# A change to a kernel

A Trainium2 kernel in raw Bass. Each change is traced through the code before it is run; then its result is given, and at the end why.

## The inputs

From the reference program:

~~~python
D_MODEL = 1024
BATCH = 1
SEQ = 256
DEPTH = 2
HEAD_DIM = 64
ROPE_DIM = HEAD_DIM // 4
ROPE_THETA = 500000.0
NORM_EPS = 1e-6
NEG_INF = -1e30
FORCE_SCORE = 1e6
NSA_HEADS = 8
NSA_KV_GROUPS = 2
NSA_HPG = NSA_HEADS // NSA_KV_GROUPS
CMP_LEN = 32
CMP_STRIDE = 16
SLC_BLOCK = 64
SLC_TOPK = 16
WINDOW = 512
FOX_HEADS = 8
Q_BLOCK = 128
SLC_SUB = 32
NSA_Q = NSA_HEADS * HEAD_DIM
NSA_KV = NSA_KV_GROUPS * HEAD_DIM
NSA_GATES = 3 * NSA_HEADS
FOX_W = FOX_HEADS * HEAD_DIM
A_SPLITS = (NSA_Q, NSA_KV, NSA_KV, NSA_KV, NSA_KV, NSA_KV, NSA_KV, NSA_GATES, FOX_W, FOX_W, FOX_W, FOX_HEADS)
IN_A_WIDTH = sum(A_SPLITS)
MIX_A_WIDTH = NSA_Q + FOX_W
GLA_HEADS = 4
GLA_DK = D_MODEL // 2
GLA_DV = D_MODEL
GLA_DK_HEAD = GLA_DK // GLA_HEADS
GLA_DV_HEAD = GLA_DV // GLA_HEADS
GLA_RANK = 16
GLA_TAU = 16.0
GLA_CHUNK = 64
C_SPLITS = (GLA_DK, GLA_DK, GLA_DV, GLA_DV, GLA_RANK)
IN_C_WIDTH = sum(C_SPLITS)
D_FF = ((8 * D_MODEL // 3 + 127) // 128) * 128
N_EXPERTS = 8
TOP_K = 2
~~~

The reference program's inputs, by name, type and shape:

~~~text
x: float32 [1, 256, 1024]
a_norm: float32 [1, 1024]
a_w_in: float32 [1, 1024, 2848]
a_q_norm: float32 [1, 64]
a_k_norm: float32 [1, 64]
a_pe_k: float32 [1, 32, 64]
a_pe_v: float32 [1, 32, 64]
a_cmp_k_w1: float32 [1, 2048, 64]
a_cmp_k_w2: float32 [1, 64, 64]
a_cmp_v_w1: float32 [1, 2048, 64]
a_cmp_v_w2: float32 [1, 64, 64]
a_gate_bias: float32 [1, 24]
a_fox_q_norm: float32 [1, 64]
a_fox_k_norm: float32 [1, 64]
a_fox_f_bias: float32 [1, 8]
a_w_out: float32 [1, 1024, 1024]
f_norm: float32 [1, 1024]
f_w_gate: float32 [1, 1024, 2816]
f_w_up: float32 [1, 1024, 2816]
f_w_down: float32 [1, 2816, 1024]
c_norm: float32 [1, 1024]
c_w_in: float32 [1, 1024, 3088]
c_w_a2: float32 [1, 16, 512]
c_b_a: float32 [1, 512]
c_o_norm: float32 [1, 256]
c_w_out: float32 [1, 1024, 1024]
m_norm: float32 [1, 1024]
m_router: float32 [1, 1024, 8]
m_w_gate: float32 [1, 8, 1024, 2816]
m_w_up: float32 [1, 8, 1024, 2816]
m_w_down: float32 [1, 8, 2816, 1024]
~~~

## The kernel

This version passes the check below. Parts that the changes do not touch are left out, as marked.

~~~python
from contextlib import ExitStack
from itertools import product
import concourse.bass as bass
import numpy as np
from concourse import mybir
F32 = mybir.dt.float32
F32R = mybir.dt.float32r
BF16 = mybir.dt.bfloat16
I32 = mybir.dt.int32
U32 = mybir.dt.uint32
ALU = mybir.AluOpType
ACT = mybir.ActivationFunctionType
AX = mybir.AxisListType
P = 128
SEQ, DM = 256, 1024
NT = SEQ // P
NK = DM // P
HD = 64
# ... lines 19 to 24 left out
CH = 256
NCH = DFF // CH
BLK = 512
UB = 4
RAW = 8
SPLIT = 4
NE = 8
# ... lines 32 to 35 left out
GH = 4
NLEV = 7
RING = 3
A_IN_CG, C_IN_CG = 6, 6
# ... lines 40 to 43 left out
U_C_IN = U_FFN + NCH * CHUNK_UNITS
U_C_OUT = U_C_IN + C_IN_CG * NK // UB
U_MOE = U_C_OUT + 2 * NK // UB
# ... lines 47 to 52 left out
C_ID, C_TRI, C_ONES, C_IOTA, C_LEV = 0, 128, 256, 384, 512
# ... lines 54 to 58 left out
C_REP = C_HMASK + 8
C_FOLD = C_REP + 2 * P
C_TOK = C_FOLD + NE
C_END = C_TOK + NT
R_QN, R_KN, R_FQ, R_FK, R_ON, R_GB, R_FB, R_EPS = 0, 64, 128, 129, 256, 258, 282, 130
R_NORM = 290
R_BA = R_NORM + 4 * NK
R_ROUTER = R_BA + GH
R_A1 = R_ROUTER + NK * NE
R_PE = R_A1 + NK * 16
R_END = R_PE + 2 * 16
# ... lines 70 to 110 left out
def trunk(nc, x_d, w_d, const_d, mask_d, small_d, comp_d, wa2_d, row_d, out_d):
    ctx = ExitStack()
    with ctx:
# ... lines 114 to 126 left out
        sw = sb("sw", [P, 384], F32R)
        cst = sb("cst", [P, C_END])
        msk_bits = sb("msk_bits", [P, 512 + P], mybir.dt.uint16)
        msk = msk_bits[:, :].bitcast(BF16)
        sml = sb("sml", [P, R_END])
        wa2 = sb("wa2", [32, 512])
        ss = sb("ss", [P, NT])
        rstd = sb("rstd", [P, NT])
# ... lines 135 to 138 left out
        mxi = sb("mxi", [P, 2, 8], U32)
# ... lines 140 to 143 left out
        class Carve:
            def __init__(self):
                self.at = 0
            def __call__(self, n, dt=F32):
                a = arena[:, self.at:self.at + n]
# ... lines 149 to 158 stand in the diff
        iota = cst[:, C_IOTA:C_IOTA + P]
        mident = msk[:, 512:512 + P]
        bank = [ctx.enter_context(nc.psum_tensor(f"bank{i}", [P, 512], F32)) for i in range(8)]
        c0 = Carve()
        front = c0(A_IN_CG * NT * BLK)
        proj4 = front.rearrange("p (c t n) -> p c t n", c=A_IN_CG, t=NT)
        proj = [proj4[:, i, :, :] for i in (5, 0, 2, 3, 4, 1)]
        qT = c0(4 * SEQ).rearrange("p (r n) -> p r n", r=4)
        keyT = c0(2 * SEQ).rearrange("p (b n) -> p b n", b=2)
# ... lines 168 to 232 left out
        hact = sb("hact", [P, 2, CH])
        h2_hi = sb("h2_hi", [P, 2, CH], F32R)
        h2_lo = sb("h2_lo", [P, 2, CH], F32R)
        picks = sb("picks", [P, 4, DM])
        hng = sb("hng", [P, NT, DM])
        y_hi = sb("y_hi", [P, DM], F32R)
# ... lines 239 to 244 stand in the diff
        tokens_d = nc.dram_tensor("tokens", (SEQ, DM), F32, kind="Internal").ap()
        sums_d = nc.dram_tensor("sums", (Y_NONE + 1, DM), F32, kind="Internal").ap()
        norm_row, zero_row = picks[:, 3, :], picks[0:1, 2, :]
        at_rank = picks[:, 0, 0:4 * P].rearrange("p (i n) -> p i n", i=4)
# ... lines 249 to 254 left out
        lg = cf(16).rearrange("p (t n) -> p t n", t=2)
        mx = cf(16).rearrange("p (t n) -> p t n", t=2)
        idf = cf(16).rearrange("p (t n) -> p t n", t=2)
        ee = cf(2)
        w12 = cf(4).rearrange("p (t n) -> p t n", t=2)
        oh = cf(2 * 16).rearrange("p (w t n) -> p w t n", w=2, t=2)
        gate = cf(24).rearrange("p (t n) -> p t n", t=2)
        slot = cf(24).rearrange("p (t n) -> p t n", t=2)
        picked = cf(16).rearrange("p (t n) -> p t n", t=2)
        cur = cf(4).rearrange("p (w t) -> p w t", w=2)
# ... lines 265 to 269 left out
        which, pos, rank_of, fits, kept, w_kept = (cf(4) for _ in range(6))
        sums_at = cf(4).bitcast(I32)
        ids = cf(2 * 16).rearrange("p (w t n) -> p w t n", w=2, t=2)
        slot_token = cf(NE).bitcast(I32)
        token_id = cst[:, C_TOK:C_TOK + NT]
        NAMES = """x_in x_in1 ident_in gain_in small_in block_in0 block_in1 block_in2 pair_in block_hi block_lo const_in tile0 half_rows late_in w_hi w_lo units_used x_ready ss rstd root_diag roots_psum roots
            hT_psum hT_hi hT sw_hi sw_lo
            dve_chain act_chain pool_chain
            y_hi xg_hi h2_hi m_h2_hi proj kc_psum kc blk hid hid_in tanh gelu cmp2
            cmp2_sb kcmp_ss kcmp_sqrt kcmp kcmpT_psum kcmpT vrep vbd squares head_ss head_sqrt head_done gate_z
# ... lines 280 to 288 stand in the diff
            return sum(NT * NK if j in GAINED else NT * 2 for j in range(g))
        def gain_col(g, k):
            return R_ON + k % 2 if g == 4 else R_NORM + NK * GAINED[g] + k
        def turned_at(g, t, k):
# ... lines 293 to 295 left out
        def in_psum(g, t, half):
            return 4 * g + (2 * half + t if g in HALF_MAJOR else 2 * t + half) + 1
# ... lines 298 to 326 left out
        def _(sp):
# ... lines 328 to 332 left out
            sp.dma_start(cst[:, C_ID:C_ID + P], const_d[:, C_ID:C_ID + P]).then_inc(S["ident_in"], 16)
            sp.dma_start(sml[:, R_NORM:R_NORM + 4 * NK], small_d[:, R_NORM:R_NORM + 4 * NK]).then_inc(S["gain_in"], 16)
# ... lines 335 to 342 left out
            for c in (slice(0, R_NORM), slice(R_NORM + 4 * NK, R_END)):
                sp.dma_start(sml[:, c], small_d[:, c]).then_inc(S["small_in"], 16)
            fetch(3)
            sp.dma_start(cst[:, C_ID + P:C_END], const_d[:, C_ID + P:C_END]).then_inc(S["const_in"], 16)
# ... lines 347 to 368 left out
            sp.wait_ge(S["route"], 1)
# ... lines 370 to 379 left out
            for i, (half, t) in enumerate(product(range(2), range(NT))):
                c = slice(half * BLK, (half + 1) * BLK)
                sp.wait_ge(S["x_ready"], n_over * 4 + (X_MOE + 5 + i))
# ... lines 383 to 385 left out
        def _(pool):
            chain = [0]
            def link(ins):
                chain[0] += 1
                ins.then_inc(S["pool_chain"], 1)
                pool.wait_ge(S["pool_chain"], chain[0])
            def inv_root(out, in_, width, n, done):
                r = in_.shape[0]
                link(nc.gpsimd.tensor_scalar(in_, in_, 1.0 / width, EPS, ALU.mult, ALU.add))
                nc.gpsimd.tensor_tensor(out, in_, mhalf[0:r, 0:n], ALU.pow).then_inc(S[done], 1)
            link(nc.gpsimd.memset(mhalf[:], -0.5))
            def norm(n):
                pool.wait_ge(S["ss"], NT * (n + 1))
                inv_root(rstd[:], ss[:], DM, NT, "rstd")
# ... lines 400 to 402 left out
            norm(2)
            for t in range(NT):
                pool.wait_ge(S["gla_ss"], GH * (t + 1))
                inv_root(ors[:, t * GH:(t + 1) * GH], oss[:, t * GH:(t + 1) * GH], 256, GH, "gla_rstd")
# ... lines 407 to 413 stand in the diff
            pool.wait_ge(S["zeroed"], 1)
            nc.gpsimd.dma_start(sums_d[Y_NONE:Y_NONE + 1, :], zero_row).then_inc(S["zero_out"], 16)
            pool.wait_ge(S["zero_out"], 16)
            pool.wait_ge(S["tokens_out"], 16 * NT)
            pool.wait_ge(S["slot_token"], 1)
            def fetch_rows(n):
                pool.wait_ge(S["xg_psum"], 2 * (n - 1))
                nc.gpsimd.indirect_dma_start(hn[:, n % 2, :], None, tokens_d[:, :],
                                             bass.IndirectOffsetOnAxis(slot_token[:, n:n + 1], 0))\
                  .then_inc(S[("rows_even", "rows_odd")[n % 2]], 16)
            fetch_rows(1)
            fetch_rows(2)
            for e in range(NE - 1):
                pool.wait_ge(S["y_out"], 2 * (e + 1))
                nc.gpsimd.dma_start(sums_d[0:Y_NONE, :].rearrange("(p e) d -> e p d", e=NE - 1)[e], ybuf[:, :]).then_inc(S["y_stored"], 16)
                if e + 3 < NE:
                    fetch_rows(e + 3)
            pool.wait_ge(S["sums_at"], 1)
            pool.wait_ge(S["y_stored"], 16 * (NE - 1))
            for i in range(4):
                nc.gpsimd.indirect_dma_start(picks[:, i, :], None, sums_d[:, :],
                                             bass.IndirectOffsetOnAxis(sums_at[:, i:i + 1], 0))\
                  .then_inc(S["picks_in"], 16)
        @block.tensor
        def _(pe):
            mm = nc.tensor.matmul
# ... lines 440 to 443 left out
            def transposes(src, g, t, ready, halves=(0, 1)):
                for half in halves:
                    ready(half)
                    for j in range(4):
                        k = half * 4 + j
                        last = nc.tensor.transpose(bank[TURN_BANKS[g][t][half]][:, j * P:(j + 1) * P],
                                                   src[:, t, k * P:(k + 1) * P], ident)
                    last.then_inc(S["hT_psum"], 1)
# ... lines 452 to 454 left out
            def keep_busy(n, b):
                for _ in range(n):
                    mm(bank[b][:, :], mident, msk[:, 0:512], start=True, stop=True)
            def small_products(g, parts, dst):
                for k in range(NK):
                    turned_k(g, 1, k)
                    w = parts[:, k, :, :].rearrange("p w n -> p (w n)")
                    mm(dst, w, hT_hi[:, k, :], start=(k == 0), stop=False)
                    last = mm(dst, w, hT_lo[:, k, :], start=False, stop=(k == NK - 1))
                return last
# ... lines 465 to 481 left out
            def by_tile(u0, cg, banks, turn=None, hook_at=None, hook=None):
                for t in range(NT):
                    for k in range(NK):
                        b = cg * NK + k
                        if (t, k) == hook_at:
                            hook()
                        if turn is not None:
                            turned_k(turn, t, k)
                        if t == 0 and u0 == U_A_IN and cg == 0:
                            if b % UB == UB - 1:
                                pe.wait_ge(S["w_lo"], b // UB + 1)
                            else:
                                pe.wait_ge(S["block_lo"], 3 * (b // UB) + b % UB + 1)
                        elif t == 0 and b % UB == 0:
                            pe.wait_ge(S["w_lo"], u0 + b // UB + 1)
                        w_h, w_l = block_at(u0, b)
                        last = mm3(bank[banks[t]][:, :], hT_hi[:, k, t * P:(t + 1) * P],
                                   hT_lo[:, k, t * P:(t + 1) * P], w_h, w_l, k == 0, k == NK - 1)
                        if t == NT - 1 and b % UB == UB - 1:
                            last.then_inc(S["units_used"], 1)
                    if t == 0:
                        last.then_inc(S["tile0"], 1)
# ... lines 504 to 600 left out
            def qk_pair(u):
# ... lines 602 to 609 left out
                for j in range(n):
                    for g in range(NG):
                        h, rows = h0 + 4 * g + j, slice(g * HD, (g + 1) * HD)
# ... lines 613 to 650 left out
            for t in range(NT):
                mm(bank[4 + t][:, :], pcT[:, t, :], vbd, start=True, stop=True).then_inc(S["cmp_o"], 1)
# ... lines 653 to 663 left out
            by_tile(U_A_OUT, 1, A_OUT_BANKS[1], None, (1, 2),
                    lambda: transposes(x, 2, 0, lambda half: pe.wait_ge(S["x_ready"], 1 + 2 * half)))
            def gate_up(i, half):
# ... lines 667 to 670 left out
                if half == 0 and i >= 2:
                    pe.wait_ge(S["hact"], i - 1)
# ... lines 673 to 681 left out
            def hidden_T(i):
                pe.wait_ge(S["hact"], i + 1)
# ... lines 684 to 688 left out
            def down(i):
# ... lines 690 to 701 left out
                elif c == NCH - 1:
                    last.then_inc(S["first_rows"], 1)
            n = len(steps)
            for i in range(n):
                gate_up(i, 0)
                if i == 0:
                    transposes(x, 2, 1, lambda half: pe.wait_ge(S["x_ready"], 2 + 2 * half))
# ... lines 709 to 715 left out
            def rows_turned(t, half):
                transposes(x, 3, t, lambda half: pe.wait_ge(S["x_ready"], 4 + 2 * t + half + 1), (half,))
            u = U_FFN + dense_d(NCH - 1)
            pe.wait_ge(S["h2T"], n)
            for half in range(2):
                for j in range(2):
                    last = mm3(bank[6 + half][:, :], h2_hi[:, (n - 1) % 2, j * P:(j + 1) * P],
                               h2_lo[:, (n - 1) % 2, j * P:(j + 1) * P], *block_at(u, 2 * j + half), False, j == 1)
                    if (half, j) == (0, 1):
                        last.then_inc(S["half_rows"], 1)
                        rows_turned(0, 0)
                    if (half, j) == (1, 0):
                        rows_turned(1, 0)
            last.then_inc(S["units_used"], 1)
# ... lines 730 to 736 stand in the diff
                for t in range(NT):
                    last = mm(bank[7][:, t * P:(t + 1) * P], ones, root_diag[:, t * P:(t + 1) * P], start=True, stop=True)
                last.then_inc(S["roots_psum"], 1)
            def decays():
                pe.wait_ge(S["a1_sb"], 1)
                for h in range(GH):
                    last = mm(bank[4 + h // 2][:, h % 2 * SEQ:(h % 2 + 1) * SEQ], wa2[:, h * P:(h + 1) * P],
# ... lines 744 to 835 left out
            pe.wait_ge(S["lev_taken"], NLEV + 2)
            mix_values(0)
            mix_values(1)
            by_tile(U_C_IN, 5, (2, 3), None, (1, 4),
# ... lines 840 to 858 stand in the diff
            mm(bank[2][:, 0:8], ones, picked[:, 0, :], start=True, stop=False)
            mm(bank[2][:, 0:8], ones, picked[:, 1, :], start=False, stop=True).then_inc(S["count"], 1)
            def dispatch(k):
                pe.wait_ge(S["hng"], NT)
                pe.wait_ge(S["disp"], k + 1)
                for half in range(2):
                    for j in range(4):
                        c = slice((half * 4 + j) * P, (half * 4 + j + 1) * P)
                        for t in range(NT):
                            last = mm(bank[(3, 7)[half]][:, j * P:(j + 1) * P], hng[:, t, c], disp[:, t, :],
# ... lines 869 to 884 left out
            def expert(e, base, par, fresh=False, drain=False, second=False):
                def split_unit(pos):
                    pe.wait_ge(S["w_lo"], e * EXP_UNITS + (U_MOE + pos + 1))
# ... lines 888 to 904 left out
                def m_down(c):
                    w = split_unit(pos_d(c, drain))
                    pe.wait_ge(S["m_h2T"], e * NCH + (c + 1))
                    if c == 0 and not fresh:
                        pe.wait_ge(S["y_out"], e * 2)
                    first, final = c in (0,), c % NCH == NCH - 1
                    for a in range(2):
                        for b in range(2):
                            j, half = (b, a) if c == NCH - 1 else (a, b)
                            last = mm3(bank[4 + half][:, :], h2_hi[:, (par + c) % 2, j * P:(j + 1) * P],
                                       h2_lo[:, (par + c) % 2, j * P:(j + 1) * P], *w(2 * j + half),
                                       first and j == 0, final and j == 1)
                        if c == NCH - 1 and a == 0:
# ... lines 918 to 923 stand in the diff
                        pe.wait_ge(S["m_hact"], e * NCH + (c - 1))
                    for half in range(2):
                        if c == 0:
                            pe.wait_ge(S["xg"], e * 2 + half + 1)
# ... lines 928 to 930 left out
                    if fresh and not drain and c == 3:
                        pe.wait_ge(S["ranks"], 1)
                        for i, (w, t) in enumerate(product(range(2), range(NT))):
                            last = mm(bank[6][:, 0:NE], at_rank[:, i, :], ids[:, w, t, :], start=(i == 0), stop=(i == 3))
                        last.then_inc(S["table"], 1)
                    if drain and c == TURN:
                        pe.wait_ge(S["disp"], e - NE + 3)
                        pe.wait_ge(S["cur"], (e - NE + 2) * 2 + 2)
# ... lines 939 to 944 left out
                    if not drain and c in (GATHER + 1, GATHER + 2):
                        half = c - GATHER - 1
                        pe.wait_ge(S[("rows_even", "rows_odd")[(e + 1) % 2]], 16 * ((e + 2) // 2))
# ... lines 948 to 958 left out
            for e in range(NE):
                expert(e, U_MOE + e * EXP_UNITS, e % 2, fresh=(e == 0), drain=(e == NE - 1))
# ... lines 961 to 965 left out
        def _(act):
            A = nc.scalar.activation
            def norm(n, t):
                if n == 0:
                    act.wait_ge(S[("x_in", "x_in1")[t]], 16)
                elif n == 2:
                    act.wait_ge(S["x_ready"], 4 + 2 * (t + 1))
                else:
                    act.wait_ge(S["x_ready"], (0, 0, 0, 8)[n] + 3 + t)
                A(hn[:, t, :], x[:, t, :], ACT.Square, accum_out=ss[:, t:t + 1]).then_inc(S["ss"], 1)
            def split(u):
                act.wait_ge(s_loaded[u % RAW], 16 * (u // RAW + 1))
                if u >= SPLIT:
                    act.wait_ge(S["units_used"], u - SPLIT + 1)
                nc.scalar.copy(whi[:, u % SPLIT, :, :], raw[:, u % RAW, :, :]).then_inc(S["w_hi"], 1)
            def turned(g, t, halves=(0, 1)):
                cols = slice(t * P, (t + 1) * P)
                for half in halves:
                    src = bank[TURN_BANKS[g][t][half]]
                    act.wait_ge(S["hT_psum"], in_psum(g, t, half))
                    if g not in GAINED:
                        nc.scalar.copy(hT_hi[:, half * 4:half * 4 + 4, cols],
                                       src[:, :].rearrange("p (k n) -> p k n", k=4)).then_inc(S["hT_hi"], 1)
                        continue
                    for j in range(4):
                        k = half * 4 + j
                        gc = gain_col(g, k)
                        A(hT_hi[:, k, cols], src[:, j * P:(j + 1) * P], ACT.Copy, scale=sml[:, gc:gc + 1])\
                          .then_inc(S["hT_hi"], 1)
# ... lines 995 to 997 left out
            def split_block(u, b):
# ... lines 999 to 1004 left out
                nc.scalar.copy(whi[:, u, b, :], raw[:, u, b, :]).then_inc(S["w_hi" if b == UB - 1 else "block_hi"], 1)
# ... lines 1006 to 1017 left out
            for parts, src in small_weights:
                nc.scalar.copy(parts[:, :, 0, :], src).then_inc(S["sw_hi"], 1)
            act.wait_ge(S["rstd"], 1)
            def head_squares(cg, which, first):
                n = BLK - first
                for t in range(NT):
                    A(sq[:, sq_at[which] + t * n:sq_at[which] + (t + 1) * n], bank[4 + 2 * (cg % 2) + t][:, first:BLK],
                      ACT.Square, scale=rstd[:, t:t + 1]).then_inc(S["squares"], 1)
# ... lines 1026 to 1033 left out
            def fox_copied(i):
                w, t, half = i // 4, i // 2 % 2, i % 2
                act.wait_ge(S["foxT_psum"], i + 1)
                A((fqT, fkT)[w][0:66, half * 4:half * 4 + 4, t * P:(t + 1) * P],
                  bank[i % 4][0:66, :].rearrange("p (h n) -> p h n", h=4), ACT.Copy,
                  scale=sml[0:66, (R_FQ, R_FK)[w]:(R_FQ, R_FK)[w] + 1]).then_inc(S["foxT"], 1)
            for cg in range(A_IN_CG):
# ... lines 1041 to 1043 left out
                if cg == A_IN_CG - 1:
# ... lines 1045 to 1047 left out
                    A(sc, sc, ACT.Exp, scale=HD ** -0.5).then_inc(S["cmp_e"], 1)
# ... lines 1049 to 1078 left out
                if cg == 2:
# ... lines 1080 to 1086 left out
                    A(fz[:, 3, :], fz[:, 2, :], ACT.Ln, bias=1.0).then_inc(S["fox_l"], 1)
            for u in range(AU):
# ... lines 1089 to 1093 left out
                for j in range(n):
                    last = A(pbuf[:, u % 2, j * kw:(j + 1) * kw], score_bank(u)[:, j * kw:(j + 1) * kw], ACT.Exp,
                             scale=HD ** -0.5, bias=negm[:, seq_of(u), h0 + j:h0 + j + 1],
# ... lines 1097 to 1108 left out
            act.wait_ge(S["rstd"], 2)
            n_steps = len(steps)
            for i, (c, t) in enumerate(steps):
# ... lines 1112 to 1117 left out
                A(sg[:, i % 2, :], bank[i % 2][:, 0:CH], ACT.Silu, scale=rstd[:, t:t + 1]).then_inc(S["silu"], 1)
                if t and c < NCH - 1:
                    split(freed + 3)
                if i >= 1:
                    act.wait_ge(S["h2T_psum"], i)
                    nc.scalar.copy(h2_hi[:, (i - 1) % 2, :], bank[2][:, 0:CH]).then_inc(S["h2_hi"], 1)
# ... lines 1124 to 1127 left out
            nc.scalar.copy(h2_hi[:, (n_steps - 1) % 2, :], bank[2][:, 0:CH]).then_inc(S["h2_hi"], 1)
# ... lines 1129 to 1136 left out
            nc.scalar.copy(roots, bank[7][:, 0:SEQ]).then_inc(S["roots"], 1)
            split(U_C_IN + 3)
            act.wait_ge(S["z"], 1)
            for h in range(GH):
                A(gz.rearrange("p (t h n) -> p t h n", t=NT, h=GH)[:, :, h, :],
                  bank[4 + h // 2][:, h % 2 * SEQ:(h % 2 + 1) * SEQ].rearrange("p (t n) -> p t n", t=NT),
                  ACT.Identity, bias=sml[:, R_BA + h:R_BA + h + 1]).then_inc(S["zb"], 1)
            act.wait_ge(S["zb"], GH)
            A(ge, gz, ACT.Abs).then_inc(S["absz"], 1)
            act.wait_ge(S["absz"], 1)
            A(ge, ge, ACT.Exp, scale=-1.0).then_inc(S["act_chain"], 1)
            act.wait_ge(S["act_chain"], 2)
            A(ge, ge, ACT.Ln, bias=1.0).then_inc(S["soft"], 1)
            split(U_C_IN + 4)
            act.wait_ge(S["logd"], 1)
            A(ga, gz, ACT.Exp, scale=1.0 / 16.0).then_inc(S["decay"], 1)
            split(U_C_IN + 5)
            split(U_C_IN + 6)
            def vr(cg, only=None):
                half = cg % 2
                for t in range(NT) if only is None else (only,):
                    if cg == 5 and t == 0:
                        act.wait_ge(S["tile0"], 4)
# ... lines 1160 to 1163 left out
                    A(dst, b[:, :], ACT.Copy if cg < 4 else ACT.Silu, scale=rstd[:, t:t + 1]).then_inc(S["gla_vr"], 1)
            def level_copy(l):
# ... lines 1166 to 1171 left out
                nc.scalar.copy(block_of(level_k(l), l - 1, 1), block_of(level_k(l - 1), l - 1, 1))                  .then_inc(S["lev_copy"], 1)
            def far_copy():
# ... lines 1174 to 1177 left out
                nc.scalar.copy(block_of(kfar, NLEV - 1, 1), block_of(level_k(NLEV - 1)[:, 0:512], NLEV - 1, 1))                  .then_inc(S["lev_copy"], 1)
# ... lines 1179 to 1203 left out
            nc.scalar.copy(far, bank[LEVEL_BANKS[NLEV]][:, :]).then_inc(S["far_sb"], 1)
# ... lines 1205 to 1207 left out
            vr(5, 0)
            turned(4, 0)
            split(U_C_IN + 13)
            vr(5, 1)
            turned(4, 1)
# ... lines 1213 to 1226 stand in the diff
            def fetched(n, par, half):
                act.wait_ge(S["xg_psum"], n * 2 + half + 1)
                nc.scalar.copy(hT_hi[:, half * 4:half * 4 + 4, par * P:(par + 1) * P],
                               bank[(3, 7)[half]][:, :].rearrange("p (k n) -> p k n", k=4)).then_inc(S["xg_hi"], 1)
            def store_sums(e):
                act.wait_ge(S["units_used"], U_MOE + (e + 1) * EXP_UNITS)
                if e:
                    act.wait_ge(S["y_stored"], 16 * e)
                for half in range(2):
                    nc.scalar.copy(ybuf[:, half * BLK:(half + 1) * BLK], bank[4 + half][:, :]).then_inc(S["y_out"], 1)
            def final_sums(kth, used):
                for half in range(2):
                    if half == 0:
                        act.wait_ge(S["first_half"], kth + 1)
# ... lines 1241 to 1244 left out
            def expert(e, base, par, loads, fresh=False, drain=False, second=False):
                def split_unit(pos):
# ... lines 1247 to 1252 left out
                    nc.scalar.copy(whi[:, u % SPLIT, :, :], raw[:, u % RAW, :, :]).then_inc(S["w_hi"], 1)
                def hidden_turned(c):
                    act.wait_ge(S["m_h2T_psum"], e * NCH + (c + 1))
                    nc.scalar.copy(h2_hi[:, (par + c) % 2, :], bank[2][:, 0:CH]).then_inc(S["m_h2_hi"], 1)
# ... lines 1257 to 1261 left out
                for c in range(NCH):
# ... lines 1263 to 1265 left out
                    act.wait_ge(S["units_used"], e * EXP_UNITS + (U_MOE + pos_g(c, 1, fresh) + 1))
                    A(sg[:, (par + c) % 2, :], bank[(par + c) % 2][:, 0:CH], ACT.Silu).then_inc(S["m_silu"], 1)
# ... lines 1268 to 1270 left out
                    if drain and c == TURN:
                        act.wait_ge(S["combT_psum"], e - NE + 2)
                        nc.scalar.copy(gslot[:, :], bank[6][:, 2 * P:2 * P + 1])
                        nc.scalar.copy(combT[:, :, :], bank[6][:, 0:2 * P].rearrange("p (t n) -> p t n", t=NT))\
# ... lines 1275 to 1277 left out
                    if c >= 2 or not fresh:
                        split_unit(pos_d(c - 2, drain) + SPLIT)
                if drain:
                    hidden_turned(NCH - 1)
# ... lines 1282 to 1287 stand in the diff
            act.wait_ge(S["route"], 1)
            n_over = act.value_load(ovi[0:1, 0:1], min_val=0, max_val=OVER_ROUNDS)
            with act.Fori(NE, NE + OVER_ROUNDS) as e:
                with act.If(n_over > e - NE):
                    expert(e, U_END, 0, lambda pos: loads_over(e, pos), fresh=True, drain=True, second=True)
        @block.vector
        def _(dve):
            V = nc.vector
            chain = [0]
            def link(ins):
                chain[0] += 1
                ins.then_inc(S["dve_chain"], 1)
                dve.wait_ge(S["dve_chain"], chain[0])
            def bc(ap, axis, n):
                a = ap.unsqueeze(axis)
                shape = list(a.shape)
                shape[axis] = n
                return a.to_broadcast(shape)
            def split(u):
                dve.wait_ge(S["w_hi"], u + 1)
                V.tensor_tensor(low[:, u % RAW, :, :], raw[:, u % RAW, :, :], whi[:, u % SPLIT, :, :].bitcast(F32),
                                ALU.subtract).then_inc(S["w_lo"], 1)
            def turned(g, t, halves=(0, 1)):
                cols = slice(t * P, (t + 1) * P)
                for half in halves:
                    src = bank[TURN_BANKS[g][t][half]]
                    if g not in GAINED:
                        at = (slice(None), slice(half * 4, half * 4 + 4), cols)
                        dve.wait_ge(S["hT_hi"], turned_at(g, t, half * 4))
                        V.tensor_tensor(hT_lo[at], src[:, :].rearrange("p (k n) -> p k n", k=4),
                                        hT_hi[at].bitcast(F32), ALU.subtract).then_inc(S["hT"], 1)
                        continue
                    dve.wait_ge(S["hT_hi"], turned_at(g, t, half * 4 + 3))
                    for j in range(4):
                        k = half * 4 + j
                        gc = gain_col(g, k)
                        V.scalar_tensor_tensor(hT_lo[:, k, cols], src[:, j * P:(j + 1) * P], sml[:, gc:gc + 1],
                                               hT_hi[:, k, cols].bitcast(F32), ALU.mult, ALU.subtract)\
                         .then_inc(S["hT"], 1)
            def residual(u0, cg, t, banks, tiles):
                if t == 0:
                    dve.wait_ge(S["tile0"], tiles)
# ... lines 1330 to 1332 left out
                V.tensor_tensor(xs, xs, bank[banks[cg][t]][:, :], ALU.add).then_inc(S["x_ready"], 1)
            def head_sums(nh, which):
# ... lines 1335 to 1337 left out
                V.tensor_reduce(hss[:, which, 0:n], s3, AX.X, ALU.add).then_inc(S["head_ss"], 1)
# ... lines 1339 to 1377 left out
            turned(0, 1)
# ... lines 1379 to 1383 left out
            dve.wait_ge(S["const_in"], 16)
            dve.wait_ge(S["small_in"], 32)
            tab = cst[:, C_ROPE:C_ROPE + 64].rearrange("p (t n) -> p t n", t=NT)
            head_roots(4, 0)
# ... lines 1388 to 1394 stand in the diff
            for v in range(2):
                dve.wait_ge(S["kc_psum"], v + 1)
                src = bank[v][0:HD, :].rearrange("p (g n) -> p g n", g=NG)
                V.tensor_copy(kc2[0:HD, v, :, :], src).then_inc(S["kc"], 1)
                V.tensor_copy(kc2[HD:P, v, :, 0:SEQ - 1], src[:, :, 1:SEQ]).then_inc(S["kc"], 1)
            dve.wait_ge(S["kc"], 4)
            for v in range(2):
                for g in range(NG):
                    first = kc2[:, v, g, :].rearrange("p (m j w) -> p j m w", j=8, w=2)[:, :, :, 0]
                    pe_ = sml[:, R_PE + 16 * v:R_PE + 16 * (v + 1)]
                    V.tensor_tensor(blkT[:, v, 0:8, g, :], first[:, :, 0:NCMP], bc(pe_[:, 0:8], 2, NCMP), ALU.add)
                    V.tensor_tensor(blkT[:, v, 8:16, g, :], first[:, :, 1:NCMP + 1], bc(pe_[:, 8:16], 2, NCMP),
                                    ALU.add).then_inc(S["blk"], 1)
# ... lines 1408 to 1410 left out
            V.tensor_tensor(gat.rearrange("p (t n) -> p t n", t=NT), proj[1][:, :, 256:280],
                            bc(sml[:, R_GB:R_GB + 24], 1, NT), ALU.add).then_inc(S["gate_z"], 1)
# ... lines 1413 to 1450 left out
            V.tensor_reduce(hss[0:30, 4, 0:1], kcm[0:30, 1, :], AX.X, ALU.add).then_inc(S["kcmp_ss"], 1)
# ... lines 1452 to 1476 left out
            V.tensor_tensor(vbd.rearrange("p (h d) -> p h d", h=NH), bc(bank[2][:, 0:HD], 1, NH),
                            bc(cst[:, C_HMASK:C_HMASK + 8], 2, HD), ALU.mult).then_inc(S["vbd"], 1)
# ... lines 1479 to 1500 left out
            V.tensor_tensor(s15, s15, bc(m3, 3, NCMP), ALU.subtract).then_inc(S["cmp_d"], 1)
            dve.wait_ge(S["cmp_e"], 1)
            link(V.tensor_reduce(sumc.rearrange("p (t h) -> p t h", t=NT), s15, AX.X, ALU.add))
            V.tensor_tensor(s16, s16, bc(cm01, 2, NH), ALU.mult).then_inc(S["cmp_p"], 1)
# ... lines 1505 to 1587 left out
            def dense_sum(t, half):
                xs = x[:, t, half * BLK:(half + 1) * BLK]
                V.tensor_tensor(xs, xs, bank[4 + 2 * t + half][:, :], ALU.add).then_inc(S["x_ready"], 1)
            dve.wait_ge(S["first_rows"], 1)
# ... lines 1592 to 1602 left out
            dve.wait_ge(S["rstd"], 3)
            V.tensor_scalar(root_diag[:, 0:P], ident, rstd[:, 0:1], None, ALU.mult)
            V.tensor_scalar(root_diag[:, P:SEQ], ident, rstd[:, 1:2], None, ALU.mult).then_inc(S["root_diag"], 1)
# ... lines 1606 to 1608 left out
            V.tensor_tensor(a1T[0:32, :], bank[6][0:32, 0:SEQ], roots[0:32, :], ALU.mult).then_inc(S["a1_sb"], 1)
# ... lines 1610 to 1621 left out
            V.scalar_tensor_tensor(gz, gz, 0.0, ge, ALU.min, ALU.subtract).then_inc(S["logd"], 1)
# ... lines 1623 to 1652 left out
            def take_same():
                for t in range(NT):
                    dve.wait_ge(S["lev_psum"], t + 1)
                    V.tensor_tensor(att[:, t, :].rearrange("p (h n) -> p h n", h=GH),
                                    bank[4 + t][:, :].rearrange("p (h n) -> p h n", h=GH), bc(ident, 1, GH), ALU.mult)                     .then_inc(S["lev_taken"], 1)
            def take(l):
# ... lines 1659 to 1667 left out
                V.copy_predicated(dst, bc(mask, 1, NT * GH), src).then_inc(S["lev_taken"], 1)
            def mixed(t, heads_):
                dve.wait_ge(S["gla_rstd"], t + 1)
                for h in heads_:
# ... lines 1672 to 1674 left out
                    V.scalar_tensor_tensor(gm[:, t, h * 256:(h + 1) * 256], b[:, i % 2 * 256:(i % 2 + 1) * 256],
                                           ors[:, i:i + 1], gr[:, t, h * 256:(h + 1) * 256], ALU.mult, ALU.mult)                     .then_inc(S["mixed"], 1)
# ... lines 1677 to 1699 left out
            mixed(0, (0, 1))
            mixed(0, (2, 3))
            turned(4, 0)
            mixed(1, (0, 1))
            split(U_C_IN + 13)
            mixed(1, (2, 3))
            turned(4, 1)
            split(U_C_OUT + 2)
            residual(U_C_OUT, 0, 0, C_OUT_BANKS, 5)
# ... lines 1709 to 1739 stand in the diff
                link(V.reciprocal(w12[:, :, 0], w12[:, :, 0]))
                link(V.tensor_tensor(w12[:, :, 1], w12[:, :, 0], ee, ALU.mult))
                link(V.memset(gate[:, :, :], 0.0))
                for t in range(NT):
# ... lines 1744 to 1752 stand in the diff
                R = OVER_ROUNDS
                link(V.tensor_tensor_scan(over[:, 1, :], ones[:, 0:8], over[:, 0, :], 0.0, ALU.mult, ALU.add))
                V.tensor_copy(ovf[:, 0:1], over[:, 1, 7:8])
                link(V.tensor_tensor(osel, bc(over[:, 1, :], 1, R), bc(iota[:, 1:R + 1], 2, NE), ALU.is_equal))
                link(V.tensor_tensor(osel, osel, bc(over[:, 0, :], 1, R), ALU.mult))
                for col in (slot, gate):
                    link(V.tensor_tensor(ovt, bc(col[:, :, 0:NE], 2, R), bc(osel, 1, NT), ALU.mult))
                    link(V.tensor_reduce(col[:, :, NE:NE + R], ovt, AX.X, ALU.add))
                link(V.tensor_scalar(slot[:, :, NE:NE + R], slot[:, :, NE:NE + R], -float(CAP), None, ALU.add))
                link(V.tensor_tensor(osel, osel, bc(iota[:, 0:NE], 1, R), ALU.mult))
                link(V.tensor_reduce(ovf[:, 1:1 + R], osel, AX.X, ALU.add))
                V.tensor_copy(ovi[:, :], ovf[0:1, :]).then_inc(S["route"], 1)
# ... lines 1765 to 1772 stand in the diff
            def four(a_):
                return a_.rearrange("p (w t) -> p w t", w=2)
            def ranks():
                link(V.tensor_tensor(spot, oh, bc(slot[:, :, 0:NE], 1, 2), ALU.mult))
                link(V.tensor_reduce(four(rank_of), spot, AX.X, ALU.add))
                for i in range(4):
                    V.tensor_scalar(at_rank[:, i, :], iota, rank_of[:, i:i + 1], None, ALU.is_equal)
                V.tensor_tensor(ids, oh, bc(bc(token_id, 1, 2), 3, NE), ALU.mult).then_inc(S["ranks"], 1)
            def positions():
                link(V.tensor_tensor(spot, oh, bc(bc(iota[:, 0:NE], 1, NT), 1, 2), ALU.mult))
                link(V.tensor_reduce(four(which), spot, AX.X, ALU.add))
                link(V.scalar_tensor_tensor(pos, rank_of, float(NE - 1), which, ALU.mult, ALU.add))
# ... lines 1785 to 1787 left out
                V.tensor_scalar(sums_at, pos, float(Y_NONE), None, ALU.add).then_inc(S["sums_at"], 1)
                link(V.tensor_tensor(four(w_kept), four(kept), w12.rearrange("p t w -> p w t"), ALU.mult))
            def combine(w, t):
                i = 2 * w + t
                dve.wait_ge(S["picks_in"], 64)
                dve.wait_ge(S["x_ready"], X_MOE + i)
                V.scalar_tensor_tensor(x[:, t, :], picks[:, i, :], w_kept[:, i:i + 1], x[:, t, :], ALU.mult, ALU.add)\
                 .then_inc(S["x_ready"], 1)
            def fetched_lower(n, par, half):
                at = (slice(None), slice(half * 4, half * 4 + 4), slice(par * P, (par + 1) * P))
                dve.wait_ge(S["xg_hi"], n * 2 + half + 1)
                V.tensor_tensor(hT_lo[at], bank[(3, 7)[half]][:, :].rearrange("p (k n) -> p k n", k=4),
                                hT_hi[at].bitcast(F32), ALU.subtract).then_inc(S["xg"], 1)
            def sums_lower(kth):
                for half in range(2):
                    dve.wait_ge(S["y_hi"], kth * 2 + half + 1)
                    ys = slice(half * BLK, (half + 1) * BLK)
                    V.scalar_tensor_tensor(y_lo[:, ys], bank[4 + half][:, :], gslot[:, 0:1], y_hi[:, ys].bitcast(F32),
                                           ALU.mult, ALU.subtract).then_inc(S["ysb"], 1)
            def scattered(kth):
                for i in range(4):
# ... lines 1809 to 1811 left out
                    V.tensor_tensor(xs, xs, bank[DRAIN_BANKS[i]][:, :], ALU.add).then_inc(S["x_ready"], 1)
            def expert(e, base, par, fresh=False, drain=False, second=False):
                def split_unit(pos):
# ... lines 1815 to 1817 left out
                    dve.wait_ge(S["w_hi"], e * EXP_UNITS + (U_MOE + pos + 1))
                    V.tensor_tensor(low[:, u % RAW, :, :], raw[:, u % RAW, :, :],
                                    whi[:, u % SPLIT, :, :].bitcast(F32), ALU.subtract).then_inc(S["w_lo"], 1)
                def hidden_lower(c):
                    dve.wait_ge(S["m_h2_hi"], e * NCH + (c + 1))
                    V.tensor_tensor(h2_lo[:, (par + c) % 2, :], bank[2][:, 0:CH],
                                    h2_hi[:, (par + c) % 2, :].bitcast(F32), ALU.subtract).then_inc(S["m_h2T"], 1)
# ... lines 1825 to 1830 left out
                for c in range(NCH):
# ... lines 1832 to 1838 left out
                    if fresh and not drain:
                        if c == 2:
                            ranks()
                        if c == 4:
                            dve.wait_ge(S["table"], 1)
                            V.tensor_copy(slot_token, bank[6][:, 0:NE]).then_inc(S["slot_token"], 1)
# ... lines 1845 to 1864 left out
            dve.wait_ge(S["count"], 1)
# ... lines 1866 to 1868 left out
            for e in range(NE):
                expert(e, U_MOE + e * EXP_UNITS, e % 2, fresh=(e == 0), drain=(e == NE - 1))
            dve.wait_ge(S["route"], 1)
# ... lines 1872 to 1875 left out
def pack_blocks(w):
    rows, cols = w.shape
# ... lines 1878 to 1894 left out
def layout(inp):
# ... lines 1896 to 1937 left out
    return {"x": a(inp["x"])[0], "weights": stream, "constants": constants(), "masks": masks(), "small": small,
            "compress": comp, "w_a2": np.tile(a(inp["c_w_a2"])[0], (2, 1)),
            "norm_row": np.tile(a(inp["m_norm"])[0], (P, 1))}
# ... lines 1941 to 1943 left out
TURN_BANKS = {0: ((0, 1), (2, 3)), 1: ((6, 7), (2, 3)), 2: ((2, 3), (4, 5)), 3: ((0, 4), (3, 5)),
              4: ((0, 1), (2, 3)), 5: ((0, 1), (2, 3))}
A_OUT_BANKS, C_OUT_BANKS = ((4, 5), (6, 7)), ((6, 4), (7, 5))
# ... lines 1947 to 1962 left out
~~~

## The check

Each version is built for the chip and then run in the instruction-level simulator with its race detector on. The run must end, and the outputs must be finite and agree with the reference within bounds. A version can fail by a data race, a semaphore race, a deadlock, NaN or inf, wrong values, a read of memory that it has not written, or a refusal by the build. The simulator fills memory that was never written with NaN and refuses most reads of bytes that still belong to an earlier tile.

## Change 1, to the kernel above

~~~diff
--- before.py
+++ after.py
@@ -149,10 +149,9 @@
                 self.at += n
                 assert self.at <= ARENA, self.at
                 return a
-        sw_router = sw[:, 0:128].rearrange("p (k w n) -> p k w n", k=NK, w=2)
+        router = sml[:, R_ROUTER:R_ROUTER + NK * NE].rearrange("p (k n) -> p k n", k=NK)
         sw_a1 = sw[:, 128:384].rearrange("p (k w n) -> p k w n", k=NK, w=2)
-        small_weights = [(sw_router, sml[:, R_ROUTER:R_ROUTER + NK * NE].rearrange("p (k n) -> p k n", k=NK)),
-                         (sw_a1, sml[:, R_A1:R_A1 + NK * 16].rearrange("p (k n) -> p k n", k=NK))]
+        small_weights = [(sw_a1, sml[:, R_A1:R_A1 + NK * 16].rearrange("p (k n) -> p k n", k=NK))]
         ident = cst[:, C_ID:C_ID + P]
         tri = cst[:, C_TRI:C_TRI + P]
         ones = cst[:, C_ONES:C_ONES + P]
@@ -239,6 +238,7 @@
         y_lo = sb("y_lo", [P, DM], F32R)
         disp = sb("disp", [P, NT, P])
         combT = sb("combT", [P, NT, P], F32R)
+        rows_T = [picks[:, t, :].rearrange("p (k n) -> p k n", k=NK) for t in range(NT)]
         gslot = sb("gslot", [P, 1])
         ybuf = sb("ybuf", [P, DM])
         mtab = sb("mtab", [P, 600])
@@ -280,9 +280,9 @@
             gate_e fox_z fox_l fox_lf cum aug headT_psum headT foxT_psum foxT foxT_late cmp_s cmp_d cmp_e cmp_p
             cmp_pT_psum cmp_pT cmp_o scores rowmax probs probsT_psum probsT pv o_done gu silu hact h2T_psum
             h2T a1 a1_sb z zb absz soft logd decay gla_qk gla_vr lev lev_copy lev_psum lev_taken far_sb gla_o gla_ss
-            gla_rstd mixed first_rows logitsT_psum logitsT logits gap gap_exp picked rank count route disp
+            gla_rstd mixed first_rows router rows_T logits gap gap_exp picked rank count route disp
             combT_psum combT xg_psum xg cur m_silu m_hact m_h2T_psum m_h2T ysb scat out
-            norm_row zeroed zero_out hng tokens_out ranks table slot_token rows_even rows_odd y_out y_stored sums_at picks_in first_half""".split()
+            norm_row zeroed zero_out hng rows tokens_out ranks table slot_token rows_even rows_odd y_out y_stored sums_at picks_in first_half""".split()
         S = {n: sem(n) for n in NAMES}
         s_loaded = [sem(f"loaded{i}") for i in range(RAW)]
         def turned_before(g):
@@ -407,7 +407,7 @@
             pool.wait_ge(S["mixed"], NT * GH)
             nc.gpsimd.dma_start(norm_row, row_d[:, :]).then_inc(S["norm_row"], 16)
             norm(3)
-            pool.wait_ge(S["hng"], NT)
+            pool.wait_ge(S["rows"], NT)
             for t in range(NT):
                 nc.gpsimd.dma_start(tokens_d[t * P:(t + 1) * P, :], hng[:, t, :]).then_inc(S["tokens_out"], 16)
             nc.gpsimd.memset(zero_row, 0.0).then_inc(S["zeroed"], 1)
@@ -730,7 +730,7 @@
             rows_turned(0, 1)
             rows_turned(1, 1)
             def low_rank():
-                pe.wait_ge(S["sw_lo"], 2)
+                pe.wait_ge(S["sw_lo"], 1)
                 small_products(3, sw_a1, bank[6][0:32, 0:SEQ]).then_inc(S["a1"], 1)
             def spread_roots():
                 pe.wait_ge(S["root_diag"], 1)
@@ -840,19 +840,25 @@
                     lambda: transposes(gm, 4, 0, lambda half: pe.wait_ge(S["mixed"], 2 * (half + 1))))
             by_tile(U_C_OUT, 0, C_OUT_BANKS[0], 4, (0, 4),
                     lambda: transposes(gm, 4, 1, lambda half: pe.wait_ge(S["mixed"], GH + 2 * (half + 1))))
-            by_tile(U_C_OUT, 1, C_OUT_BANKS[1], None, (1, 2),
-                    lambda: transposes(x, 5, 0, lambda half: pe.wait_ge(S["x_ready"], 8 + 1 + 2 * half)))
-            transposes(x, 5, 1, lambda half: pe.wait_ge(S["x_ready"], 8 + 2 + 2 * half))
-            keep_busy(3, 5)
-            small_products(5, sw_router, bank[4][0:16, 0:SEQ]).then_inc(S["logitsT_psum"], 1)
-            keep_busy(3, 5)
-            pe.wait_ge(S["logitsT"], 1)
-            for t in range(NT):
-                last = mm(bank[4][:, SEQ + t * 8:SEQ + t * 8 + 8], hact[0:16, 0, t * P:(t + 1) * P],
-                          cst[0:16, C_FOLD:C_FOLD + NE], start=True, stop=True)
-            last.then_inc(S["logits"], 1)
-            keep_busy(12, 5)
-            pe.wait_ge(S["picked"], 1)
+            def early_rows():
+                transposes(x, 5, 0, lambda half: pe.wait_ge(S["x_ready"], 8 + 1 + 2 * half))
+                transposes(x, 5, 1, lambda half: pe.wait_ge(S["x_ready"], 8 + 2), (0,))
+            def logits(t, half):
+                pe.wait_ge(S["rows_T"], 2 * t + half + 1)
+                for k in range(4 * half, 4 * half + 4):
+                    last = mm(bank[4][:, SEQ + 8 * t:SEQ + 8 * t + 8], rows_T[t][:, k, :], router[:, k, :],
+                              start=(k == 0), stop=(k == NK - 1))
+                if half:
+                    last.then_inc(S["logits"], 1)
+            by_tile(U_C_OUT, 1, C_OUT_BANKS[1], None, (1, 2), early_rows)
+            pe.wait_ge(S["router"], 1)
+            logits(0, 0)
+            transposes(x, 5, 1, lambda half: pe.wait_ge(S["x_ready"], 8 + 4), (1,))
+            logits(0, 1)
+            logits(1, 0)
+            logits(1, 1)
+            keep_busy(5, 5)
+            pe.wait_ge(S["picked"], 2)
             mm(bank[1][:, 0:8], tri, picked[:, 0, :], start=True, stop=True)
             mm(bank[1][:, 8:16], ones, picked[:, 0, :], start=True, stop=False)
             mm(bank[1][:, 8:16], tri, picked[:, 1, :], start=False, stop=True).then_inc(S["rank"], 1)
@@ -918,6 +924,7 @@
                             last.then_inc(S["first_half"], 1)
                     last.then_inc(S["units_used"], 1)
                 if second:
+                    pe.wait_ge(S["rows"], NT)
                     dispatch(e - NE + 2)
                 for c in range(NCH):
                     if c >= 2 or not fresh:
@@ -1213,14 +1220,19 @@
             split(U_C_OUT + 2)
             split(U_C_OUT + 3)
             split(U_MOE)
-            turned(5, 0)
+            split(U_MOE + 1)
+            def rows_turned(t, half):
+                act.wait_ge(S["hT_psum"], in_psum(5, t, half))
+                nc.scalar.copy(rows_T[t][:, half * 4:half * 4 + 4, :],
+                               bank[TURN_BANKS[5][t][half]][:, :].rearrange("p (k n) -> p k n", k=4))\
+                  .then_inc(S["rows_T"], 1)
+            rows_turned(0, 0)
+            rows_turned(0, 1)
+            rows_turned(1, 0)
             norm(3, 0)
-            split(U_MOE + 1)
-            turned(5, 1)
+            split(U_MOE + 2)
+            rows_turned(1, 1)
             norm(3, 1)
-            act.wait_ge(S["logitsT_psum"], 1)
-            nc.scalar.copy(hact[0:16, 0, :], bank[4][0:16, 0:SEQ]).then_inc(S["logitsT"], 1)
-            split(U_MOE + 2)
             split(U_MOE + 3)
             act.wait_ge(S["gap"], 1)
             A(ee, ee, ACT.Exp).then_inc(S["gap_exp"], 1)
@@ -1282,6 +1294,9 @@
                     final_sums(e - NE + 1, (e + 1) * EXP_UNITS + U_MOE)
             for half in range(2):
                 fetched(0, 0, half)
+            act.wait_ge(S["rstd"], 4)
+            for t in range(NT):
+                A(hng[:, t, :], hng[:, t, :], ACT.Copy, scale=rstd[:, t:t + 1]).then_inc(S["rows"], 1)
             for e in range(NE):
                 first = U_MOE + e * EXP_UNITS
                 expert(e, first, e % 2, lambda pos: 16 * ((first + pos) // RAW + 1), fresh=(e == 0), drain=(e == NE - 1))
@@ -1388,7 +1403,8 @@
             link(head_scale(keys, 4, 0, R_KN, keys))
             rope(keys, tab, 4, four(rA, 4), four(rB, 4)).then_inc(S["head_done"], 1)
             split(5)
-            dve.wait_ge(S["sw_hi"], 2)
+            dve.wait_ge(S["sw_hi"], 1)
+            V.tensor_tensor(router, router, bc(sml[:, R_NORM + 3 * NK:R_NORM + 4 * NK], 2, NE), ALU.mult).then_inc(S["router"], 1)
             for parts, src in small_weights:
                 V.tensor_tensor(parts[:, :, 1, :], src, parts[:, :, 0, :].bitcast(F32), ALU.subtract)\
                  .then_inc(S["sw_lo"], 1)
@@ -1709,31 +1725,29 @@
             split(U_C_OUT + 3)
             residual(U_C_OUT, 0, 1, C_OUT_BANKS, 5)
             split(U_MOE)
+            split(U_MOE + 1)
             residual(U_C_OUT, 1, 0, C_OUT_BANKS, 6)
-            turned(5, 0)
+            def weighted(t):
+                V.tensor_tensor(hng[:, t, :], x[:, t, :], norm_row, ALU.mult).then_inc(S["hng"], 1)
+            dve.wait_ge(S["norm_row"], 16)
+            weighted(0)
             residual(U_C_OUT, 1, 1, C_OUT_BANKS, 6)
-            split(U_MOE + 1)
-            turned(5, 1)
-            dve.wait_ge(S["rstd"], 4)
-            def normed(t):
-                V.scalar_tensor_tensor(hng[:, t, :], x[:, t, :], rstd[:, t:t + 1], norm_row, ALU.mult, ALU.mult)\
-                 .then_inc(S["hng"], 1)
-            dve.wait_ge(S["norm_row"], 16)
-            normed(0)
-            dve.wait_ge(S["logits"], 1)
-            for t in range(NT):
-                link(V.tensor_scalar(lg[:, t, :], bank[4][:, SEQ + 8 * t:SEQ + 8 * t + 8], rstd[:, t:t + 1], None,
-                                     ALU.mult))
-            for t in range(NT):
+            weighted(1)
+            link(V.memset(slot[:, :, :], -1.0))
+            def chosen(t):
+                dve.wait_ge(S["logits"], t + 1)
+                link(V.tensor_copy(lg[:, t, :], bank[4][:, SEQ + 8 * t:SEQ + 8 * t + 8]))
                 link(V.max(mx[:, t, :], lg[:, t, :]))
                 link(V.max_index(mxi[:, t, :], mx[:, t, :], lg[:, t, :]))
-            link(V.tensor_copy(idf, mxi[:, :, :]))
-            V.tensor_tensor(ee, mx[:, :, 1], mx[:, :, 0], ALU.subtract).then_inc(S["gap"], 1)
-            for t in range(NT):
-                for w in range(2):
-                    V.tensor_scalar(oh[:, w, t, :], iota[:, 0:8], idf[:, t, w:w + 1], None, ALU.is_equal)
-            link(V.memset(slot[:, :, :], -1.0))
-            V.tensor_tensor(picked, oh[:, 0, :, :], oh[:, 1, :, :], ALU.add).then_inc(S["picked"], 1)
+                link(V.tensor_copy(idf[:, t, :], mxi[:, t, :]))
+                V.tensor_scalar(oh[:, 0, t, :], iota[:, 0:8], idf[:, t, 0:1], None, ALU.is_equal)
+                link(V.tensor_scalar(oh[:, 1, t, :], iota[:, 0:8], idf[:, t, 1:2], None, ALU.is_equal))
+                V.tensor_tensor(picked[:, t, :], oh[:, 0, t, :], oh[:, 1, t, :], ALU.add).then_inc(S["picked"], 1)
+            chosen(0)
+            chosen(1)
+            link(V.tensor_tensor(ee, mx[:, :, 1], mx[:, :, 0], ALU.subtract))
+            dve.wait_ge(S["rstd"], 4)
+            V.tensor_tensor(ee, ee, rstd[:, :], ALU.mult).then_inc(S["gap"], 1)
             def gates():
                 dve.wait_ge(S["gap_exp"], 1)
                 link(V.tensor_scalar(w12[:, :, 0], ee, 1.0, None, ALU.add))
@@ -1744,9 +1758,8 @@
                     link(V.tensor_scalar(gate[:, t, 0:8], oh[:, 0, t, :], w12[:, t, 0:1], None, ALU.mult))
                     link(V.scalar_tensor_tensor(gate[:, t, 0:8], oh[:, 1, t, :], w12[:, t, 1:2], gate[:, t, 0:8],
                                                 ALU.mult, ALU.add))
-            normed(1)
             dve.wait_ge(S["rank"], 1)
-            dve.wait_ge(S["picked"], 1)
+            dve.wait_ge(S["picked"], 2)
             link(V.tensor_tensor(slot[:, :, 0:8], bank[1][:, 0:16].rearrange("p (t n) -> p t n", t=NT), picked, ALU.mult))
             link(V.tensor_scalar(slot[:, :, 0:8], slot[:, :, 0:8], -1.0, None, ALU.add))
             def overflow():
@@ -1765,8 +1778,13 @@
             def prepare(col, k, before_gates=None):
                 V.tensor_copy(cur[:, 0, :].unsqueeze(2), slot[:, :, bass.ds(col, 1)]).then_inc(S["cur"], 1)
                 dve.wait_ge(S["cur"], k * 2 + 1)
-                V.tensor_scalar(disp[:, 0, :], iota, cur[:, 0, 0:1], None, ALU.is_equal)
-                V.tensor_scalar(disp[:, 1, :], iota, cur[:, 0, 1:2], None, ALU.is_equal).then_inc(S["disp"], 1)
+                for t in range(NT):
+                    if before_gates is None:
+                        last = V.tensor_scalar(disp[:, t, :], iota, cur[:, 0, t:t + 1], None, ALU.is_equal)
+                    else:
+                        last = V.tensor_scalar(disp[:, t, :], iota, cur[:, 0, t:t + 1], rstd[:, t:t + 1],
+                                               ALU.is_equal, ALU.mult)
+                last.then_inc(S["disp"], 1)
                 if before_gates is not None:
                     before_gates()
                 V.tensor_copy(cur[:, 1, :].unsqueeze(2), gate[:, :, bass.ds(col, 1)]).then_inc(S["cur"], 1)
~~~

### Trace

1. The hunks, in the diff's order.
   - Router carve: `sw_router` is dropped, and `router` becomes an F32 view of `sml`, [P, 8, 8]. `small_weights` keeps only `sw_a1`.
   - `rows_T`: views of `picks[:, 0, :]` and `picks[:, 1, :]`.
   - Names: `router` and `rows_T` replace the two `logitsT` names, and `rows` is added.
   - Pool: the token stores wait on `rows` instead of `hng`.
   - PE `low_rank`: waits `sw_lo` 1.
   - PE routing: `early_rows`, `logits(t, half)` into bank 4 columns 256..271, `keep_busy(5, 5)`, `picked` 2.
   - PE `second`: waits `rows` before `dispatch`.
   - ACT: `rows_turned` copies banks 0..3 to `rows_T`, and the splits move.
   - ACT: `hng` is scaled in place, `rows` +2.
   - DVE: `router` is multiplied in place by gain 3.
   - DVE: `weighted`, `chosen(t)` and `ee` times `rstd`.
   - DVE: `picked` 2, and `disp` scaled by `rstd` in `prepare` when `before_gates` is given.

2. Router weights. Is `router` complete before PE reads it? DVE passes `dve.wait_ge(S["small_in"], 32)` and then runs `V.tensor_tensor(router, router, bc(...))`. Shapes: [P, 8] becomes [P, 8, 8], which matches the `p (k n)` view. PE has `pe.wait_ge(S["router"], 1)` before `logits(0, 0)`. The ACT loop over `small_weights` no longer touches those columns. The DVE wait on `gain_in` would stand in lines left out. `sw_hi` and `sw_lo` each reach 1 with one entry left, and the waits ask for 1.

3. Arithmetic. Logits without `rstd` keep their order per token, because `rstd` is positive. The softmax gap is `(mx1 - mx0) * rstd`, and DVE has `rstd` 4 before it. Gain times router, row by row, equals the old gained transpose times router. The values agree.

4. Early transposes. With `C_OUT_BANKS = ((6, 4), (7, 5))`, `x_ready` goes to 9 (cg 0, t 0, bank 6), 10 (cg 0, t 1, bank 4), 11 (cg 1, t 0, bank 7), 12 (cg 1, t 1, bank 5). `early_rows` at (1, 2) waits 9, 11 and 10. `tile0` 6 is raised at the end of t = 0, before the hook, so 11 can arrive. DVE puts `split(U_MOE + 1)` before that residual. It needs ACT's `split(U_MOE + 1)`, which needs `units_used` at U_MOE - 2 = U_C_OUT + 2, so both cg 0 units. Those are finished before cg 1 starts. No cycle there.

5. ACT `split(U_MOE + 2)` needs `units_used` U_C_OUT + 3, raised at t = 1, k = 3 of cg 1, after the hook. ACT reaches it after `rows_turned(1, 0)` and `norm(3, 0)`, which need only the hook's transposes and `x_ready` 11. `split(U_MOE + 3)` needs all four units, and PE raises the last without waiting on ACT. This closes.

6. Turn banks. Banks 0..3 held group 4. PE's `turned_k(4, t, k)` in cg 0 waits for DVE's last reads of both tiles, so the group 5 transposes write free banks. The order is (0,0), (0,1), (1,0), (1,1), as `2 * t + half` counts. The old code issued g = 5 in that order too, so the index is right if 5 is outside `HALF_MAJOR`.

7. `rows_T` in `picks` 0 and 1: `norm_row` is row 3 and `zero_row` row 2, so they are disjoint. `at_rank` covers `picks[:, 0, 0:512]` and is written in `ranks()`, after DVE has waited for `logits` 2. PE's reads of tile 0 and tile 1 end before that increment, since matmuls complete in order. Closed.

8. Bank 4, first use. Does `logits(0, 0)` with `start=True` meet the cg 0, t 1 residual read? PE waited `x_ready` 10 for the half-0 transposes of tile 1. That is DVE's read of bank 4, so it is ordered.

9. Bank 4, second use. Two groups share the bank: t = 0 at columns 256..263, t = 1 at 264..271. Group 0 closes in `logits(0, 1)` before group 1's `start=(k == 0)`, so cleared bits lose nothing.
   What about the readers? PE issues `logits(0, 1)`, whose last matmul does `last.then_inc(S["logits"], 1)`, giving 1. It then runs `logits(1, 0)` after `pe.wait_ge(S["rows_T"], 3)` and `logits(1, 1)` after `rows_T` 4.
   DVE in `chosen(0)` does `dve.wait_ge(S["logits"], 1)` and then `V.tensor_copy(lg[:, 0, :], bank[4][:, SEQ:SEQ + 8])`.

10. Is anything ordering that read against the eight matmuls of tile 1? PE's waits after `logits` 1 are `rows_T` 3 and 4, both raised by ACT from transposes. Neither depends on DVE's copy out of bank 4. The next PE wait on DVE is `picked` 2, after all the logits. DVE waits only for `logits` 1. So a DVE read of bank 4, all four quadrants, is unordered with TensorE writes to the same quadrants of that bank.
    The Trainium skill's PSUM page says a TensorE write and a VectorE read on one bank × quadrant raise `PSUM_COLLISION` even at disjoint columns, and that guarding goes by bank, not address. The removed code raised `logits` once, after both tiles, with DVE waiting before either read. This suspicion stays open and becomes the finding.

11. Can they meet in time? `logits(1, 0)` follows at once, because `rows_T` 3 precedes `norm(3, 0)` on ACT. `logits(1, 1)` waits for a 512-element ACT copy. DVE first runs `weighted(1)` over 1024 fp32 elements and a memset, starting from the same `x_ready` 12. Both spans are around a microsecond, so an overlap is plausible and nothing excludes it.

12. `hng`. Dispatch 0 reads `hng` unscaled with a scaled `disp`. ACT rescales in place only after `fetched(0, 0, half)` for both halves, which waits `xg_psum` 2, so PE has read all of it. Pool waits `rows` 2 before storing, and the overflow dispatch waits `rows` too. None of ACT's prerequisites needs Pool's stores. That the first `prepare` call passes `before_gates`, and no other does, stands in lines left out.

13. The rest of DVE. `idf[:, t, :]` is linked before the two compares, and the second compare is linked before `picked[:, t, :]`. `picked` reaches 2, and PE and DVE both wait 2. The `slot` memset comes after `x_ready` 12, when PE's transposes of `gm` are done. `keep_busy(5, 5)` writes bank 5 after `rows_T` 4, which follows the last residual read of it. These hold.

14. Weighing. Values, counts and deadlock paths hold on the printed lines. The one fault is in step 10: after the first `logits` increment, DVE reads bank 4 while PE may still write tile 1's logits there, with no semaphore between them. The forecast is a PSUM bank conflict, a data race. The remaining doubt is whether the detector goes by bank when the columns are disjoint and the accesses might not overlap in time.

Verdict before the run: it fails with a data race (chance of passing: 17 in 100).

### Result

The version failed with a data race.

~~~text
RaceCondition: Single-core race (core 0)
READ(x) without proper synchronization with prior op WRITE(x) which is DVE instruction #422, but this READ is only synchronized with DVE instructions through #418.
Prior Instruction I-11148 : DVE TensorTensor wait:S[tile0]>=6 out=[dt.float32@x_set+512:[[2048, 128], [1, 512]]] in=[dt.float32@x_set+512:[[2048, 128], [1, 512]], dt.float32@bank7_set:[[512, 128], [1, 512]]] op=AluOpType.add  update:S[x_ready]++1
Current Instruction I-11150 : DVE TensorTensor wait:S[norm_row]>=16 out=[dt.float32@hng_set:[[2048, 128], [1, 1024]]] in=[dt.float32@x_set:[[2048, 128], [1, 1024]], dt.float32@picks_set+3072:[[4096, 128], [1, 1024]]] op=AluOpType.mult  update:S[hng]++1
~~~

## Trying a fix

The message sets `weighted(0)` (I-11150), which reads all 1024 columns of `x[:, 0, :]`, against the residual add I-11148, DVE instruction #422, which writes columns 512 to 1023 of that tile from `bank7_set`. The read is synchronized with DVE only through #418. The add raises `x_ready` to 11, but DVE waits only for `norm_row` 16, which counts Pool's DMA. Queue order does not make the written data visible. The removed `rstd` 4 wait covered this: ACT's squares, and through them Pool's roots, follow `x_ready`. The change dropped that wait ahead of the products, so the line `weighted(0)` set it off. `weighted(1)` has the same slip directly after the add that raises `x_ready` to 12. A repair has to supply the add's completion before each read. Waiting on `x_ready` 11 and 12 does so without restoring the dependence on `rstd`.

~~~diff
--- before.py
+++ after.py
@@ -1731,6 +1731,8 @@
                 V.tensor_tensor(hng[:, t, :], x[:, t, :], norm_row, ALU.mult).then_inc(S["hng"], 1)
             dve.wait_ge(S["norm_row"], 16)
+            dve.wait_ge(S["x_ready"], 8 + 3)
             weighted(0)
             residual(U_C_OUT, 1, 1, C_OUT_BANKS, 6)
+            dve.wait_ge(S["x_ready"], 8 + 4)
             weighted(1)
             link(V.memset(slot[:, :, :], -1.0))
~~~

Each product now follows the completion of the last add into its tile, and the lower count covers the first half too. Both increments come from DVE instructions issued before the waits, so no cycle arises, and no count changes. The remaining risk is a fault the first one hid: the bank 4 overlap of step 10, if the detector judges by bank rather than by bytes, or an ordering in left-out lines. The columns there are disjoint, so a pass is more likely. Chance of passing: 79 in 100.

The patched version failed with a data race.

~~~text
PsumBankConflict: PSUM bank conflict (core 0): DVE READ(bank4) and the earlier PE WRITE(bank4) both use PSUM bank 4, partitions 0-31, and nothing orders them: the earlier instruction is PE instruction #2247 and engine DVE is only synchronized with PE instructions through #2239. Two engines may not access one 2048-byte PSUM bank within the same 32-partition quadrant at the same time, reads included and whether or not their bytes overlap (here partitions 0-127 on PE and 0-127 on DVE): the bank is one single-ported RAM per partition and the hardware does not arbitrate. On trn2 the NEFF runs to completion and NRT reports TRAINIUM_NC_ERROR_TYPE_PSUM_COLLISION (NRT_EXEC_COMPLETED_WITH_ERR, code 1004), a colliding read can return corrupted data and a colliding Activation or DVE write is mostly dropped; measured for every pairing of a PE write, an Activation read or write and a DVE read or write in one block, clean across quadrants and across banks. Order the two with a semaphore wait, or put them on different banks. (neuron-cc's scheduler fences such pairs, in a pass concourse does not run;
~~~

### A second try, on top of the first

The first fault is gone: its cause was right, its patch held, and the bank 4 fault it hid now shows. The message, cut at its end, names a DVE read of bank 4 ordered after PE only through #2239, while the write is PE #2247. The difference is the eight matmuls of `logits(1, 0)` and `logits(1, 1)`. PE raises `logits` to 1 after tile 0 and goes on; `chosen(0)` waits for 1 and copies columns 256 to 263, while tile 1's sums go to 264 to 271 of the same bank. Disjoint columns do not help. A repair has to give tile 1 its own bank, since waiting for both tiles would undo the per-tile start. Bank 6 serves: PE's transposes waited for `x_ready` 9, DVE's read of it in the cg 0, tile 0 residual. Bank 5 would meet `keep_busy(5, 5)`.

~~~diff
--- before.py
+++ after.py
@@ -847,5 +847,5 @@
                 pe.wait_ge(S["rows_T"], 2 * t + half + 1)
                 for k in range(4 * half, 4 * half + 4):
-                    last = mm(bank[4][:, SEQ + 8 * t:SEQ + 8 * t + 8], rows_T[t][:, k, :], router[:, k, :],
+                    last = mm(bank[4 + 2 * t][:, SEQ + 8 * t:SEQ + 8 * t + 8], rows_T[t][:, k, :], router[:, k, :],
                               start=(k == 0), stop=(k == NK - 1))
                 if half:
@@ -1739,5 +1739,5 @@
             def chosen(t):
                 dve.wait_ge(S["logits"], t + 1)
-                link(V.tensor_copy(lg[:, t, :], bank[4][:, SEQ + 8 * t:SEQ + 8 * t + 8]))
+                link(V.tensor_copy(lg[:, t, :], bank[4 + 2 * t][:, SEQ + 8 * t:SEQ + 8 * t + 8]))
                 link(V.max(mx[:, t, :], lg[:, t, :]))
                 link(V.max_index(mxi[:, t, :], mx[:, t, :], lg[:, t, :]))
~~~

`chosen(0)` now reads bank 4 while PE writes bank 6, and `chosen(1)` reads bank 6 only after `logits` 2. PE's `keep_busy` stays on bank 5, and its wait for `picked` 2 puts any later write to banks 4 and 6 after both copies. No count or space changes. The remaining risk is another unordered pair in left-out lines or in the rescaling of `hng`, which earlier failures kept from showing. Chance of passing: 84 in 100.

The patched version passed the check.

The pass confirms that the order on `x` and the separate bank together close both reported pairs; the patched version was not run on a chip. The two `x_ready` waits were tested together, so the one before `weighted(1)` is not proven alone. The second try's sentence that a repair has to give tile 1 its own bank was too strict: a wait on PE before `logits(1, 0)` for the completion of the copy in `chosen(0)` would also order the pair, and `chosen(0)` would still start on tile 0's logits. The patch cures both faults and keeps the per-tile start of the logits and the products ahead of `rstd`. It gives up only the unordered overlap of each product with the add before it, and takes eight columns of bank 6.

## Why change 1 failed

The rule that decides the first fault is from the Trainium skill's VectorE page: DVE program order and the DRAIN do not make a read-after-write safe. The page measured staleness where a reader started on the tail just written. Here the reader passes 512 older columns first, so harm on a chip is unclear. Before the change, `normed` read `x` behind `rstd` 4, which follows `ss`, and ACT raises `ss` for each tile only after the add.

The second fault falls under the PSUM page's rule that two engines are kept apart by bank × quadrant, not by address. A single `logits` increment after both tiles used to supply that order.

The trace in hindsight. The forecast was right about the outcome, a data race, but not about the cause that was reported first. Step 14's "The one fault is in step 10" is false: the unordered read of `x` in `weighted(0)` is a second one. Step 13, "The rest of DVE", never tested that pair, and step 11 mentions `weighted(1)` only for its duration.

Step 10's hazard is real. The run of the first try reported it once the order on `x` was in place, which also settles step 14's doubt: the detector goes by bank, even for disjoint columns. The patched version puts tile 1 in bank 6 and leaves tile 0 in bank 4.

Step 6 rests on the left-out `turned_k` and `HALF_MAJOR`, and step 12 on left-out `prepare` calls.

To carry over. When a change moves a DVE read ahead of a cross-engine wait, check whether that wait was also what ordered the read after an earlier DVE write of the same bytes; queue order and the DRAIN do not supply that order. When it splits one increment into several, check whether a reader on another engine, released early, shares a PSUM bank and quadrant with writes still to come; if it does, order them with a wait or use different banks or quadrants.
